# A change to a kernel

A Trainium2 kernel in raw Bass. Each change is traced through the code before it is run; then its result is given, and at the end why.

## The inputs

From the reference program:

~~~python
D_MODEL = 1024
BATCH = 1
SEQ = 2048
DEPTH = 1
DEC_BATCH = 8
DEC_SEQ = 4
PAST_LEN = 8192
PAGE_SIZE = 128
HEAD_DIM = 64
MIX_WIDTH = D_MODEL
N_HEADS_SB = (MIX_WIDTH // HEAD_DIM) // 2
N_HEADS_DIL = MIX_WIDTH // HEAD_DIM - N_HEADS_SB
W_SB = N_HEADS_SB * HEAD_DIM
W_DIL = N_HEADS_DIL * HEAD_DIM
DILATIONS = ((128, 1), (512, 4), (2048, 16))
W_MAX = max(w for w, _ in DILATIONS)
ROT_DIM = HEAD_DIM // 4
ROPE_THETA = 500000.0
Q_BLOCK = 128
PLE_DIM = 256
SB_BIAS_INIT = -8.0
EPS = 1e-6
kernel_name = "hymba_stickbreak_dilated_decoder_step"
_drawn_inputs = setup_inputs
def setup_inputs(seed: int = 0) -> dict:
    key = jax.random.key(seed)
    ks = jax.random.split(key, 24)
    f32 = jnp.float32
    n_pages = PAST_LEN // PAGE_SIZE
    n_used = DEC_BATCH * n_pages
    n_phys = n_used + max(1, n_used // 4)
    n_buf = min(W_MAX, PAST_LEN)
    nrm = lambda k, shp, sc=1.0: jax.random.normal(k, shp, f32) * sc
    page_table = jax.random.permutation(ks[0], n_phys)[:n_used].reshape(DEC_BATCH, n_pages).astype(jnp.int32)
    return {
        "x_prompt": nrm(ks[1], (BATCH, SEQ, D_MODEL)),
        "x_sample": nrm(ks[2], (DEC_BATCH, DEC_SEQ, D_MODEL)),
        "cache_k_sb": nrm(ks[3], (DEPTH, n_phys, PAGE_SIZE, N_HEADS_SB, HEAD_DIM)),
        "cache_v_sb": nrm(ks[4], (DEPTH, n_phys, PAGE_SIZE, N_HEADS_SB, HEAD_DIM)),
        "cache_k_win": nrm(ks[5], (DEPTH, DEC_BATCH, n_buf, N_HEADS_DIL, HEAD_DIM)),
        "cache_v_win": nrm(ks[6], (DEPTH, DEC_BATCH, n_buf, N_HEADS_DIL, HEAD_DIM)),
        "page_table": page_table,
        "p_prompt": nrm(ks[7], (DEPTH, BATCH, SEQ, PLE_DIM)),
        "p_sample": nrm(ks[8], (DEPTH, DEC_BATCH, DEC_SEQ, PLE_DIM)),
        "attn_norm": 1.0 + nrm(ks[9], (DEPTH, D_MODEL), 0.02),
        "w_in": nrm(ks[10], (DEPTH, D_MODEL, 4 * MIX_WIDTH), D_MODEL ** -0.5),
        "sb_bias": SB_BIAS_INIT + nrm(ks[18], (DEPTH, N_HEADS_SB), 0.1),
        "q_norm_dil": 1.0 + nrm(ks[11], (DEPTH, HEAD_DIM), 0.02),
        "k_norm_dil": 1.0 + nrm(ks[12], (DEPTH, HEAD_DIM), 0.02),
        "out_norm_sb": 1.0 + nrm(ks[13], (DEPTH, W_SB), 0.02),
        "out_norm_dil": 1.0 + nrm(ks[14], (DEPTH, W_DIL), 0.02),
        "w_out": nrm(ks[15], (DEPTH, MIX_WIDTH, D_MODEL), MIX_WIDTH ** -0.5),
        "w_ple": nrm(ks[16], (DEPTH, PLE_DIM, D_MODEL), PLE_DIM ** -0.5),
        "w_ple_gate": nrm(ks[17], (DEPTH, D_MODEL, D_MODEL), D_MODEL ** -0.5),
    }
def setup_inputs(seed=0):
    import zlib
    import numpy as np
    out = dict(_drawn_inputs(seed))
    spreads = {}
    factors = {'attn_norm': 2.82,
     'q_norm_dil': 8.0,
     'k_norm_dil': 3.121,
     'out_norm_sb': 8.0,
     'out_norm_dil': 8.0}
    for name, (base, spread) in spreads.items():
        noise = np.random.default_rng([zlib.crc32(name.encode()), seed]).standard_normal(out[name].shape)
        drawn = base * np.exp(spread * noise) if base else spread * noise
        out[name] = __import__('jax').numpy.asarray(drawn.astype(out[name].dtype))
    for name, factor in factors.items():
        out[name] = (out[name] * factor).astype(out[name].dtype)
    return out
~~~

## The kernel

This version passes the check below. Parts that the changes do not touch are left out, as marked.

~~~python
import math
import concourse.bass as bass
from concourse import mybir
from contextlib import ExitStack
F32 = mybir.dt.float32
F32R = mybir.dt.float32r
I32 = mybir.dt.int32
ALU = mybir.AluOpType
ACT = mybir.ActivationFunctionType
AX = mybir.AxisListType
P = 128
D = 1024
SEQ = 2048
DEC_B, DEC_S = 8, 4
NS = DEC_B * DEC_S
H, DH = 8, 64
W = H * DH
PAIRS = H // 2
# ... lines 19 to 22 left out
TILES = SEQ // P
KC = D // P
# ... lines 25 to 28 left out
class Mem:
# ... lines 30 to 40 left out
    def sem(self, name):
        self.used.append(self.nc.alloc_semaphore(name=f"{self.tag}_{name}"))
        return self.used[-1]
    def sems(self, name, n):
        return [self.sem(f"{name}{i}") for i in range(n)]
# ... lines 46 to 49 left out
def flat(ap):
    n = len(ap.shape)
    if n == 5:
        return ap.rearrange("a b s h d -> (a b s) (h d)")
    return ap
def hold(eng, sem, value):
    eng.wait_ge(sem, value)
    if not isinstance(value, int):
        eng.sem_inc(TICK[0], 1)
TICK = [None]
def steps(eng, body):
    for item in (0, 1, 2):
        body(item, item % 2, item // 2)
    with eng.Fori(1, TILES // 2 - 1) as o:
        body(1 + 2 * o, 1, o)
        body(2 + 2 * o, 0, o + 1)
    for item in (TILES - 1, TILES):
        body(item, item % 2, item // 2)
def following(item, slot, use):
    return item + 1, 1 - slot, use + slot
def first(item):
# ... lines 71 to 83 stand in the diff
    C0 = half * GROUPS * W
    C1 = GROUPS * W
    QK_STEPS = 6
    ctx = ExitStack()
    with ctx:
# ... lines 89 to 103 left out
        else:
            x_in = m.sb("x_in", [P, 2, D])
            junk = m.sb("junk", [P, D])
            ident = m.sb("ident", [P, P])
            ps_T = m.ps("ps_T", [P, 2, 512])
        ps_G = m.ps("ps_G", [P, GROUPS, 512])
        w_loaded = m.sems("w_loaded", 4)
        w_hi_done = m.sem("w_hi_done")
        w_split = m.sem("w_split")
        consts = m.sem("consts")
        norm_loaded = m.sem("norm_loaded")
        mhalf_set = m.sem("mhalf_set")
        x_loaded = m.sems("x_loaded", 2)
        grp_done = m.sem("grp_done")
        evacuated = m.sem("evacuated")
        stored = [m.sems(f"stored{g}_", 2) for g in range(GROUPS)]
# ... lines 120 to 156 left out
        def loaded(eng, c):
            if c < AHEAD:
                eng.wait_ge(ahead_loaded[c], 16)
            else:
                eng.wait_ge(w_loaded[c % 4], 16 * ((c - AHEAD) // 4 + 1))
        def kept(item, slot):
            n = rows_of(item)
            by_chunk = "p (c r) -> p c r"
            hi, lo, scale = t["xT_hi"][bass.ts(item, P), :], t["xT_lo"][bass.ts(item, P), :], t["x_scale"][bass.ts(item, P), :]
# ... lines 166 to 170 left out
        def _(sp):
# ... lines 172 to 174 left out
            if not mixer_b:
                sp.dma_start(ident[:, :], t["ident"][:, :]).then_inc(consts, 16)
# ... lines 177 to 186 left out
            if mixer_b:
                for i, n in enumerate(("q_norm_dil", "k_norm_dil")):
                    sp.dma_start(g_qk[:, i, :], t[n][0:1, :].to_broadcast([P, DH])).then_inc(consts, 16)
                sp.dma_start(rope[:, :, :], t["rope"].rearrange("n p r -> p n r")).then_inc(consts, 16)
            def load(item, slot):
                n = rows_of(item)
                sp.dma_start(x_in[0:n, slot, :], x_p[bass.ts(item - 1, P), :]).then_inc(x_loaded[slot], 16)
            def body(item, slot, use):
# ... lines 195 to 201 stand in the diff
                                .then_inc(ahead_loaded[c], 16)
                if not last(item) and mixer_b:
# ... lines 204 to 233 left out
        def _(pool):
            nc.gpsimd.memset(mhalf[:, :], -0.5).then_inc(mhalf_set, 1)
            hold(pool, mhalf_set, 1)
            def rms(item, slot, use):
# ... lines 238 to 242 left out
                nc.gpsimd.tensor_scalar(stat[0:n, slot, 1:2], stat[0:n, slot, 0:1], 1.0 / D, EPS,
                                        ALU.mult, ALU.add).then_inc(mean_done, 1)
# ... lines 245 to 271 left out
        def _(dve):
            dve.wait_ge(norm_loaded, 16)
            def split(c):
                k, cols = c // 2, slice((c % 2) * D, (c % 2 + 1) * D)
# ... lines 276 to 279 left out
            def low_parts(item, slot, use):
# ... lines 281 to 283 left out
                for b in range(2):
                    dve.wait_ge(hi_done, 2 * item + b + 1)
                    src = ps_T[:, b, :].rearrange("p (c r) -> p c r", r=P)[:, :, 0:n]
# ... lines 287 to 331 left out
        def _(act):
            load_exp_ln_table(nc, act)
            act.wait_ge(norm_loaded, 16)
            def high_w(c):
                k, cols = c // 2, slice((c % 2) * D, (c % 2 + 1) * D)
# ... lines 337 to 339 left out
            def high_parts(item, slot, use):
# ... lines 341 to 346 left out
                for b in range(2):
                    act.wait_ge(x_turned, 2 * item + b + 1)
                    src = ps_T[:, b, :].rearrange("p (c r) -> p c r", r=P)[:, :, 0:n]
                    nc.scalar.activation(xT_hi[:, slot, 4 * b:4 * b + 4, 0:n], src, ACT.Copy).then_inc(hi_done, 1)
            def body(item, slot, use):
# ... lines 352 to 356 left out
                for g in range(GROUPS):
# ... lines 358 to 361 left out
                    nc.scalar.activation(out[0:n, slot, g * W:(g + 1) * W], ps_G[0:n, g, :], ACT.Copy,
                                         scale=stat[0:n, slot, r:r + 1]).then_inc(evacuated, 1)
# ... lines 364 to 380 left out
        def _(pe):
            def turn(item, slot, use):
# ... lines 383 to 392 left out
            def body(item, slot, use):
# ... lines 394 to 398 left out
                if first(item):
                    for k in range(KC):
                        pe.wait_ge(w_split, 2 * k + 2)
                        for g in range(GROUPS):
                            cols = slice(g * W, (g + 1) * W)
# ... lines 404 to 414 left out
                for g in range(GROUPS):
                    if not first(item):
                        pe.wait_ge(evacuated, GROUPS * item - GROUPS + g + 1)
                    for k in range(KC):
                        cols = slice(g * W, (g + 1) * W)
# ... lines 420 to 426 left out
                    if g == 1 and not last(item) and not mixer_b:
                        turn(*following(item, slot, use))
            if not mixer_b:
                pe.wait_ge(consts, 16)
                turn(0, 0, 0)
            steps(pe, body)
def stick_breaking_prompt(nc, t, held, pair_loaded, dil_qk_loaded):
    QT = 512 // P
    NQ = TILES // QT
    STEPS = []
    for Q in range(NQ):
        for s in range(QT * Q + QT):
# ... lines 439 to 445 stand in the diff
        return (g // NP,) + STEPS[g % NP]
    def first_col(g):
        p, Q, j, s = step(g)
        return max(0, j - QT * Q) * P
    def diagonal(g):
        p, Q, j, s = step(g)
        return j >= QT * Q
    def scaled_to(g):
# ... lines 454 to 480 stand in the diff
        ident = m.sb("ident", [P, P])
        ident_r = m.sb("ident_r", [P, P], F32R)
# ... lines 483 to 494 left out
        qk_in = held[:, :].rearrange("p (a n d) -> p a n d", a=2, d=P)
        v_all = m.sb("v_all", [P, TILES, W])
        T_hi = m.sb("T_hi", [P, 2, 2, SEQ], F32R)
        T_lo = m.sb("T_lo", [P, 2, 2, SEQ], F32R)
        el = m.sb("el", [P, 2, 2, 512])
        sp_ = m.sb("sp", [P, 2, 2, 512])
# ... lines 501 to 503 left out
        E = m.sb("E", [P, 3, 512])
        LE = m.sb("LE", [P, 2, 512])
        acc = m.sb("acc", [P, 2, 512])
        o_out = m.sb("o_out", [P, 2, TILES, P])
# ... lines 508 to 518 stand in the diff
        z_done = m.sem("z_done")
        exp_done = m.sem("exp_done")
        ln_done = m.sem("ln_done")
# ... lines 522 to 527 left out
        a_done = m.sem("a_done")
        av_done = m.sem("av_done")
        L_read = m.sem("L_read")
        acc_done = m.sem("acc_done")
# ... lines 532 to 553 stand in the diff
            else:
# ... lines 555 to 575 stand in the diff
                sp.dma_start(o_rows[:, tiles, (PAIRS - 1) * P:PAIRS * P],
                             o_out[:, (PAIRS - 1) % 2, tiles, :]).then_inc(o_stored, 16)
            sp.wait_ge(o_stored, 16 * (PAIRS - 1 + NQ))
        @block.gpsimd
        def _(pool):
            nc.gpsimd.memset(zeros[:, :], 0.0).then_inc(zeroed, 1)
            nc.gpsimd.memset(lift[:, :], 0.0).then_inc(zeroed, 1)
            pool.wait_ge(zeroed, 2)
            for r in range(0, P, 32):
                nc.gpsimd.memset(lift[r:r + 1, :], 1.0).then_inc(zeroed, 1)
            def high(g):
                c, b = first_col(g), g % 2
                for h in range(2):
                    pool.wait_ge(sp_done, 2 * g + h + 1)
# ... lines 590 to 602 stand in the diff
            dve.wait_ge(zeroed, 6)
            nc.vector.tensor_copy(lift_r[:, :], lift[:, :]).then_inc(set_up, 1)
            nc.vector.tensor_scalar(later_r[:, :], suffix[:, 0, :], -NEG, None, ALU.mult).then_inc(set_up, 1)
            dve.wait_ge(set_up, 5)
            nc.vector.tensor_tensor(bias_lo[:, :], bias[:, :], bias_hi[:, :].bitcast(F32), ALU.subtract).then_inc(set_up, 1)
            dve.wait_ge(set_up, 6)
            for h in range(2):
                for n, part in enumerate((bias_hi, bias_lo)):
                    r = slice(h * DH + 32 * n, h * DH + 32 * n + 32)
                    nc.vector.tensor_copy(bias_at[r, :], part[r, h:H:2].bitcast(F32)).then_inc(set_up, 1)
            dve.wait_ge(set_up, 10)
            for h in range(2):
                nc.vector.tensor_copy(all_r[:, h, (1 - h) * DH:(2 - h) * DH], zeros[:, 0:DH]).then_inc(set_up, 1)
# ... lines 616 to 626 stand in the diff
                    dve.wait_ge(ln_done, g + 1)
                if g >= 2:
                    dve.wait_ge(lo_done, 2 * g + h - 3)
                nc.vector.scalar_tensor_tensor(out=sp_[:, b, h, c:512], in0=Z[:, z(g), h, c:512], scalar=LINEAR,
                                               in1=el[:, b, h, c:512], op0=ALU.max, op1=ALU.min).then_inc(sp_done, 1)
            def low(g, h):
                c, b = first_col(g), g % 2
                dve.wait_ge(hi_done, 2 * g + h + 1)
                nc.vector.tensor_tensor(sp_lo[:, b, h, c:512], sp_[:, b, h, c:512],
                                        sp_hi[:, b, h, c:512].bitcast(F32), ALU.subtract).then_inc(lo_done, 1)
            def scale(g):
                p, Q, j, s = step(g)
                c, c0 = first_col(g), 512 if s == 0 else first_col(g - 1)
                dve.wait_ge(av_done, g + 1)
                if s == 0 and NQ * p + Q >= 2:
                    dve.wait_ge(o_turned, NQ * p + Q - 1)
                if c < c0:
                    op = nc.vector.tensor_copy(acc[:, Q % 2, c:c0], L[:, c:c0])
                if c0 < 512:
                    dve.wait_ge(E_done, scaled_to(g))
                    op = nc.vector.tensor_tensor(LE[:, g % 2, c0:512], L[:, c0:512], E[:, g % 3, c0:512], ALU.mult)
                op.then_inc(L_read, 1)
            def add(g):
                p, Q, j, s = step(g)
                if s > 0:
                    c0 = first_col(g - 1)
                    dve.wait_ge(L_read, g + 1)
                    if scaled_to(g) > 1:
# ... lines 655 to 692 stand in the diff
                if g >= 2:
                    act.wait_ge(sp_done, 2 * g - 2)
                nc.scalar.activation(el[:, g % 2, :, c:512], Z[:, z(g), :, c:512], ACT.Exp).then_inc(exp_done, 1)
            def ln(g):
                c = first_col(g)
                act.wait_ge(exp_done, g + 1)
                nc.scalar.activation(el[:, g % 2, :, c:512], el[:, g % 2, :, c:512], ACT.Ln, bias=1.0).then_inc(ln_done, 1)
            def weights(g):
                c = first_col(g)
                act.wait_ge(sum_done, 2 * g + 2)
                if g >= 2:
                    act.wait_ge(av_done, g - 1)
                nc.scalar.activation(a[:, g % 2, :, c:512], Z[:, z(g), :, c:512], ACT.Exp).then_inc(a_done, 1)
            def left(g):
                c0 = first_col(g - 1)
                act.wait_ge(total_done, totals_to(g - 1))
# ... lines 709 to 750 stand in the diff
                    nc.tensor.matmul(Z[:, z(g), h, c:512], lift_r[r, :], bias_row[r, p, c:512], start=True, stop=False,
                                     skip_group_check=True)
                if diagonal(g):
                    for h in range(2):
                        nc.tensor.matmul(Z[:, z(g), h, c:c + P], ident_r[:, :], later_r[:, :], start=False, stop=False,
                                         skip_group_check=True)
                for n, (kt, qt) in enumerate(((T_hi, T_hi), (T_lo, T_hi), (T_hi, T_lo))):
                    for h in range(2):
                        r = slice(h * DH, (h + 1) * DH)
                        mm = nc.tensor.matmul(Z[:, z(g), h, c:512], kt[r, p % 2, 1, keys], qt[r, p % 2, 0, qs],
                                              start=False, stop=(n == 2), skip_group_check=True)
                        if n == 2:
# ... lines 763 to 768 stand in the diff
                                     stop=False, skip_group_check=True)
                for h in range(2):
                    pe.wait_ge(lo_done, 2 * g + h + 1)
                    nc.tensor.matmul(Z[:, z(g), h, c:512], suf_r[:, :], sp_lo[:, b, h, c:512], start=False,
                                          stop=True, skip_group_check=True).then_inc(sum_done, 1)
            def totals(g):
                c, b, (p, Q, j, s) = first_col(g), g % 2, step(g)
                if j == 0:
                    return
                if scaled_to(g) > 0:
                    pe.wait_ge(E_done, scaled_to(g))
                for n, part in enumerate((sp_hi, sp_lo)):
                    for h in range(2):
                        mm = nc.tensor.matmul(total[:, c:512], all_r[:, h, :], part[:, b, h, c:512],
                                              start=(s == 0 and n == 0 and h == 0), stop=(j == 1 and n == 1 and h == 1),
                                              skip_group_check=True)
                mm.then_inc(total_done, 1)
            def weigh(g):
                c, (p, Q, j, s) = first_col(g), step(g)
                if p == 0 and s == 0 and Q < 2:
                    pe.wait_ge(v_loaded[Q], 16)
                pe.wait_ge(a_done, g + 1)
                if g > 0:
                    pe.wait_ge(L_read, g)
                for h in range(2):
# ... lines 794 to 817 stand in the diff
        sp.dma_start(view[:, i, :, :], src.rearrange("(n p) c -> p n c", p=P)[:, :, p * P:(p + 1) * P]).then_inc(loaded, 16)
def paged_constants(held):
    C, views, at = H * DEC_S, {}, 0
    for name, rows, shape in (("ident", P, (P,)), ("own", P, (W,)), ("pick", P, (DEC_S,)), ("newer", P, (P,)),
# ... lines 822 to 824 left out
        view = held[0:rows, at:at + size]
        views[name] = view.rearrange("p (a b) -> p a b", a=shape[0]) if len(shape) == 2 else view
        at += size
    return views
def load_paged_constants(sp, t, held, loaded):
    v = paged_constants(held)
    sp.dma_start(v["qk_new"][:, 0, :], t["q_sb_s"]).then_inc(loaded, 16)
    sp.dma_start(v["qk_new"][:, 1, :], flat(t["k_sb_s"])).then_inc(loaded, 16)
    sp.dma_start(v["v_new"], flat(t["v_sb_s"])).then_inc(loaded, 16)
    for name, src in (("ident", "ident"), ("own", "own_head4"), ("pick", "pick4"), ("newer", "newer"), ("every", "every"),
                      ("spread", "spread"), ("fresh", "fresh")):
        sp.dma_start(v[name], t[src]).then_inc(loaded, 16)
    for c in range(P // DEC_S):
        h = c % H
        sp.dma_start(v["bias"][c * DEC_S:(c + 1) * DEC_S, :], t["sb_bias"][0:1, h:h + 1].to_broadcast([DEC_S, 1])) \
            .then_inc(loaded, 16)
def dilated_prompt(nc, t, held, dil_qk_loaded, paged_loaded):
    DILS = (1, 4, 16)
# ... lines 843 to 847 left out
    NI = len(ITEMS)
    G = NI * PAIRS
    FILLS = 8
    CLOSES = [br == 2 or x % 4 == 2 for br, x in ITEMS]
    GROUPS = sum(CLOSES)
# ... lines 853 to 880 left out
    with ctx:
        m = Mem(nc, ctx, "dil")
        ident = m.sb("ident", [P, P])
# ... lines 884 to 888 left out
        T_hi = m.sb("T_hi", [P, 2, 2, SEQ], F32R)
        T_lo = m.sb("T_lo", [P, 2, 2, SEQ], F32R)
# ... lines 891 to 896 left out
        o_out = m.sb("o_out", [P, 2, TILES, P])
        Z = m.ps("Z", [P, 4, 512])
        ps_T = m.ps("ps_T", [P, 2, 512])
        O = m.ps("O", [P, 512])
        OB = m.ps("OB", [P, 512])
        ident_loaded = m.sem("ident_loaded")
        masks_loaded = m.sem("masks_loaded")
        consts_r = m.sem("consts_r")
        v_loaded = m.sems("v_loaded", 2)
        qk_odd_loaded = m.sem("qk_odd_loaded")
        turned = m.sem("turned")
        turn_hi = m.sem("turn_hi")
        turn_lo = m.sem("turn_lo")
# ... lines 910 to 917 left out
        o_turned = m.sem("o_turned")
# ... lines 919 to 928 left out
        def _(sp):
            sp.dma_start(ident[:, :], t["ident"][:, :]).then_inc(ident_loaded, 16)
            def load_v(b):
                p, br = b // NB, b % NB
                cols, runs = slice(p * P, (p + 1) * P), TILES // DILS[br]
# ... lines 934 to 951 left out
        def _(pool):
            def store(b):
                p, br = b // NB, b % NB
                cols, runs = slice(p * P, (p + 1) * P), TILES // DILS[br]
# ... lines 956 to 971 left out
        def _(dve):
# ... lines 973 to 976 left out
            def low(p, f, src):
                dve.wait_ge(turn_hi, FILLS * p + f + 1)
                cols = slice((f % 4) * 512, (f % 4 + 1) * 512)
# ... lines 980 to 1005 left out
            def put_out(g):
                p, br, x = item(g)
                b, x4 = branch(g), x - x % 4
                dve.wait_ge(o_turned, group(g) + 1)
                dve.wait_ge(inv_done, group(g) + 1)
                if x4 == 0 and b >= 2:
                    dve.wait_ge(stored[b % 2], 2 * 16 * dmas_to(b - 2))
                nc.vector.tensor_tensor(o_out[:, b % 2, x4:x4 + 4, :].rearrange("p n (h d) -> p (n h) d", d=DH),
                                        OB[:, :].rearrange("p (n d) -> p n d", d=DH),
                                        inv[:, group(g) % 2, :, :].rearrange("p n h -> p (n h)").unsqueeze(2)
                                        .to_broadcast([P, 8, DH]), ALU.mult).then_inc(o_scaled, 1)
                if ends(g):
                    dve.wait_ge(ln_done, b + 1)
                    nc.vector.tensor_tensor(lse[:, b % 2, :, :], lse[:, b % 2, :, :], keep[:, b % 2, 0, :, :],
                                            ALU.subtract).then_inc(lse_done, 1)
# ... lines 1021 to 1035 left out
        def _(act):
            load_exp_ln_table(nc, act)
            def high(p, f, src):
                act.wait_ge(turned, FILLS * p + f + 1)
                nc.scalar.activation(T_hi[:, p % 2, f // 4, (f % 4) * 512:(f % 4 + 1) * 512], src, ACT.Copy).then_inc(turn_hi, 1)
# ... lines 1041 to 1045 left out
            def weights(g):
                p, br, x = item(g)
                b, nt = branch(g), count(g)
                w = 512 // nt
                for h in range(2):
                    act.wait_ge(max_done, 2 * g + h + 1)
                    if g >= 2:
                        act.wait_ge(pt_done[h], g - 1)
                    for n in range(nt):
                        cols = slice(n * w, (n + 1) * w)
                        e = nc.scalar.activation(sc[:, g % 2, h, cols], Z[:, 2 * (g % 2) + h, cols], ACT.Exp,
                                                 bias=keep[:, b % 2, 0, x + n, h:h + 1],
                                                 accum_out=keep[:, b % 2, 1, x + n, h:h + 1])
                    e.then_inc(exp_done, 1)
# ... lines 1060 to 1134 left out
            def turn_out(g):
                pe.wait_ge(oT_copied, group(g) + 1)
                for n in range(4):
                    tr = nc.tensor.transpose(OB[:, n * P:(n + 1) * P], oT[:, n * P:(n + 1) * P], ident[:, :])
                tr.then_inc(o_turned, 1)
# ... lines 1140 to 1168 left out
def stick_breaking_sample(nc, t, held, paged_loaded):
    C = H * DEC_S
    NC = 4
    GP = 4
# ... lines 1173 to 1176 left out
    RING = 2 * NC
    LANES = PAGE // GP
    GROUPS = PAGES // GP
    TB = 4
    ctx = ExitStack()
    with ctx:
        m = Mem(nc, ctx, "sbs")
        views = paged_constants(held)
        ident, own, pick, newer, every, spread, bias, fresh, qk_new, v_new = (
            views[n] for n in ("ident", "own", "pick", "newer", "every", "spread", "bias", "fresh", "qk_new", "v_new"))
        every_table = m.sb("every_table", [P, DEC_B * PAGES], I32)
        page_f = m.sb("page_f", [P, DEC_B * GROUPS])
        rows = m.sb("rows", [P, DEC_B * GROUPS], I32)
# ... lines 1190 to 1203 left out
        sp_ = m.sb("sp", [P, CK])
# ... lines 1205 to 1212 left out
        Z = m.ps("Z", [P, 512])
        AT = m.ps("AT", [P, 512])
# ... lines 1215 to 1227 left out
        k_loaded = m.sems("k_loaded", RING)
        v_loaded = m.sems("v_loaded", RING)
# ... lines 1230 to 1242 left out
        a_done = m.sem("a_done")
# ... lines 1244 to 1419 left out
            def weights(n):
                act.wait_ge(arg_done, n + 1)
                nc.scalar.activation(a[:, :], a[:, :], ACT.Exp).then_inc(a_done, 1)
# ... lines 1423 to 1500 left out
            def weigh(n):
                b, s = n // NSB, n % NSB
                for j in range(NC):
                    q = NC * n + j
                    pe.wait_ge(v_loaded[q % RING], 16 * (q // RING + 1))
                pe.wait_ge(aT_copied, n + 1)
                if s == 0:
                    if b > 0:
                        pe.wait_ge(o_masked, b)
                    nc.tensor.matmul(O[0:C, :], aT_new[:, b, :], v_new[:, :], start=True, stop=False)
                for i in range(GP):
                    for j in range(NC):
                        mm = nc.tensor.matmul(O[j * C:(j + 1) * C, :], aT[:, i, j * C:(j + 1) * C], v_ring[:, (NC * n + j) % RING, i, :],
                                              start=(s == 0 and i == 0 and j > 0), stop=(s == NSB - 1 and i == GP - 1))
                mm.then_inc(av_done, 1)
# ... lines 1516 to 1553 left out
def dilated_sample(nc, t):
    C = H * DEC_S
    E = 4
    STEPS = DEC_B // E
    NA = 512 // P
# ... lines 1559 to 1561 left out
    with ctx:
        m = Mem(nc, ctx, "dls")
        ident = m.sb("ident", [P, P])
# ... lines 1565 to 1584 left out
        F = m.ps("F", [P, 512])
        O = m.ps("O", [P, 512])
        R = m.ps("R", [P, 512])
        consts = m.sem("consts")
# ... lines 1589 to 1593 left out
        k_loaded = m.sems("k_loaded", E)
        v_loaded = m.sems("v_loaded", 2)
        v_new_loaded = m.sem("v_new_loaded")
        turned = m.sem("turned")
# ... lines 1598 to 1676 left out
            def weights(st):
                dve.wait_ge(consts, 16 * 4)
                dve.wait_ge(scored, 2 * st + 2)
                if st > 0:
                    dve.wait_ge(p_turned, st)
                nc.vector.tensor_tensor(s[:, 0:1024], Sc[:, :, :].rearrange("p a c -> p (a c)"), mask[:, 0:1024], ALU.add)
                nc.vector.tensor_tensor(s[:, 1024:KEYS], F[:, 0:DEC_S], mask[:, 1024:KEYS], ALU.add).then_inc(masked, 1)
                dve.wait_ge(masked, st + 1)
                nc.vector.tensor_reduce(stat[:, st, 0:1], s[:, :], AX.X, ALU.max, negate=True).then_inc(max_done, 1)
                dve.wait_ge(exp_done, st + 1)
                nc.vector.tensor_tensor(s[:, :], s[:, :], count[:, :], ALU.mult).then_inc(counted, 1)
                dve.wait_ge(counted, st + 1)
                nc.vector.tensor_reduce(stat[:, st, 1:2], s[:, :], AX.X, ALU.add).then_inc(summed, 1)
                dve.wait_ge(summed, st + 1)
                nc.vector.reciprocal(stat[:, st, 2:3], stat[:, st, 1:2]).then_inc(inv_done, 1)
                dve.wait_ge(p_turned, st + 1)
                nc.vector.tensor_copy(pT[:, NA:NT, :], ps_T[:, 1, :].rearrange("p (n c) -> p n c", c=P)).then_inc(p_copied[1], 1)
# ... lines 1694 to 1795 left out
def merge(nc, t):
    PC = PLE // P
    N = TILES + 1
    ctx = ExitStack()
    with ctx:
# ... lines 1801 to 1821 left out
        ident = m.sb("ident", [P, P])
        T = m.ps("T", [P, 2, 512])
# ... lines 1824 to 1826 left out
        consts = m.sem("consts")
# ... lines 1828 to 2097 left out
            def high(i, hi, hi_done, turned):
                n = rows_of(i)
                for b in range(2):
                    act.wait_ge(turned, 2 * i + b + 1)
                    src = T[:, b, :].rearrange("p (c r) -> p c r", r=P)[:, :, 0:n]
                    nc.scalar.activation(hi[:, 4 * b:4 * b + 4, 0:n], src, ACT.Copy).then_inc(hi_done, 1)
# ... lines 2104 to 2235 left out
def build(nc, t):
# ... lines 2237 to 2243 left out
    with nc.semaphore("tick") as tick:
        TICK[0] = tick
        ahead_loaded = [nc.alloc_semaphore(name=f"ahead_loaded{c}") for c in range(4)]
        pair_loaded = [nc.alloc_semaphore(name=f"pair_loaded{x}") for x in range(4)]
        dil_qk_loaded = nc.alloc_semaphore(name="dil_qk_loaded")
        paged_loaded = nc.alloc_semaphore(name="paged_loaded")
        with nc.sbuf_tensor("held", [P, 2 * TILES * P], F32) as held:
# ... lines 2251 to 2279 left out
    before = np.where(k >= q, 0.0, NEG)
# ... lines 2281 to 2301 left out
    entry, new_tok = np.arange(NS)[None, None, :] // DEC_S, np.arange(NS)[None, None, :] % DEC_S
# ... lines 2303 to 2323 left out
~~~

## The check

Each version is built for the chip and then run in the instruction-level simulator with its race detector on. The run must end, and the outputs must be finite and agree with the reference within bounds. A version can fail by a data race, a semaphore race, a deadlock, NaN or inf, wrong values, a read of memory that it has not written, or a refusal by the build. The simulator fills memory that was never written with NaN and refuses most reads of bytes that still belong to an earlier tile.

## Change 1, to the kernel above

~~~diff
--- before.py
+++ after.py
@@ -71,13 +71,12 @@
     return isinstance(item, int) and item == 0
 def last(item):
     return isinstance(item, int) and item == TILES
-def load_prompt_pair(sp, t, held, p, loaded):
+def load_prompt_quarter(sp, t, held, p, Q, loaded):
     qk_in = held[:, :].rearrange("p (a n d) -> p a n d", a=2, d=P)
-    rows = [r.rearrange("(n p) c -> p n c", p=P) for r in (t["q_sb"], flat(t["k_sb_p"]))]
-    for n in range(2):
-        tiles = slice(n * TILES // 2, (n + 1) * TILES // 2)
-        for i in range(2):
-            sp.dma_start(qk_in[:, i, tiles, :], rows[i][:, tiles, p * P:(p + 1) * P]).then_inc(loaded[2 * i + n], 16)
+    tiles = slice(Q * TILES // 4, (Q + 1) * TILES // 4)
+    for i, src in enumerate((t["q_sb"], flat(t["k_sb_p"]))):
+        rows = src.rearrange("(n p) c -> p n c", p=P)
+        sp.dma_start(qk_in[:, i, tiles, :], rows[:, tiles, p * P:(p + 1) * P]).then_inc(loaded[Q], 16)
 def project(nc, t, half, held, ahead_loaded, pair_loaded):
     mixer_b = half == 1
     GROUPS = 4
@@ -195,7 +194,8 @@
                 n = rows_of(item)
                 if isinstance(item, int) and item == TILES - 1:
                     if mixer_b:
-                        load_prompt_pair(sp, t, held, 0, pair_loaded)
+                        for Q in range(4):
+                            load_prompt_quarter(sp, t, held, 0, Q, pair_loaded)
                     else:
                         for c in range(4):
                             sp.dma_start(next_rows[:, c, :], w_rows[:, c // 2, C1 + (c % 2) * D:C1 + (c % 2 + 1) * D]) \
@@ -439,7 +439,9 @@
             STEPS.append((Q, QT * Q + QT - 1 - s, s))
     NP = len(STEPS)
     G = NP * PAIRS
-    FILLS = 4
+    NALL = NQ * PAIRS
+    EARLY = 2
+    PIECES = 3
     ZS = 3
     LINEAR = 30.0
     def step(g):
@@ -454,27 +456,29 @@
         return g + 1 - NQ * (g // NP) - sum(x[2] == 0 for x in STEPS[:g % NP + 1])
     def totals_to(g):
         return g + 1 - NQ * (g // NP) - sum(x[1] == 0 for x in STEPS[:g % NP + 1])
-    def closing(p, Q):
-        return NP * p + max(n for n, x in enumerate(STEPS) if x[0] == Q)
-    FILL_AT = {}
-    for p in range(PAIRS):
-        for f in range(FILLS):
-            FILL_AT.setdefault(0 if p == 0 else NP * (p - 1) + 8 * (f + 1), []).append(("fill", p, f))
-    TURN_AT = {closing(p, Q) + 5: ("turn", p, Q) for p in range(PAIRS) for Q in range(NQ)}
-    SLOTS = []
-    for g in range(G):
-        SLOTS += FILL_AT.get(g, [])
-        if g in TURN_AT:
-            SLOTS.append(TURN_AT[g])
-        SLOTS.append(("step", g, None))
-    K = len(SLOTS)
-    SLOTS.append(("turn", PAIRS - 1, NQ - 1))
-    SLOT = {x: n % ZS for n, x in enumerate(SLOTS)}
-    TAKEN_FROM = {x: SLOTS[n - ZS] for n, x in enumerate(SLOTS) if n >= ZS}
+    def quarter(g):
+        return NQ * step(g)[0] + step(g)[1]
+    def closing(n):
+        return NP * (n // NQ) + max(i for i, x in enumerate(STEPS) if x[0] == n % NQ)
     def z(g):
-        return SLOT["step", g, None]
-    def entry(k):
-        return SLOTS[k] if 0 <= k < K else (None, None, None)
+        return g % ZS
+    def fills_to(n):
+        return min(n, EARLY) if n <= EARLY else EARLY + PIECES * (n - EARLY)
+    def fill_at(g):
+        p, Q, j, s = step(g)
+        n = quarter(g) + EARLY
+        if s >= PIECES or n >= NALL:
+            return None
+        t0 = QT * (n % NQ)
+        a, b = ((0, 1), (1, 3), (3, 4))[s]
+        return fills_to(n) + s, n // NQ, t0 + a, t0 + b
+    def fill_cols(g):
+        c = first_col(g)
+        p, piece_p, a, b = fill_at(g)
+        return slice(c - (b - a) * P, c)
+    def turn_at(g):
+        n = quarter(g) - EARLY
+        return n if step(g)[3] == 0 and n >= 0 else None
     ctx = ExitStack()
     with ctx:
         m = Mem(nc, ctx, "sbp")
@@ -508,11 +512,11 @@
         Z = m.ps("Z", [P, ZS, 2, 512])
         total = m.ps("total", [P, 512])
         L = m.ps("L", [P, 512])
+        ident_loaded = m.sem("ident_loaded")
         consts = m.sem("consts")
         zeroed = m.sem("zeroed")
         set_up = m.sem("set_up")
         v_loaded = m.sems("v_loaded", 2)
-        q_loaded, k_loaded = pair_loaded[0:2], pair_loaded[2:4]
         turned = m.sem("turned")
         turn_hi = m.sem("turn_hi")
         turn_lo = m.sem("turn_lo")
@@ -532,22 +536,15 @@
         o_turned = m.sem("o_turned")
         o_copied = m.sem("o_copied")
         o_stored = m.sem("o_stored")
-        q_rows = t["q_sb"].rearrange("(n p) c -> p n c", p=P)
-        k_rows = flat(t["k_sb_p"]).rearrange("(n p) c -> p n c", p=P)
         v_rows = flat(t["v_sb_p"]).rearrange("(n p) c -> p n c", p=P)
         o_rows = t["o_sb"].rearrange("(n p) c -> p n c", p=P)
         block = ctx.enter_context(nc.Block())
-        def wait_free(eng, entry):
-            last_use = TAKEN_FROM.get(entry)
-            if last_use is None:
+        def wait_free(eng, g):
+            if g < ZS:
+                if g > 0:
+                    eng.wait_ge(turn_lo, g)
                 return
-            kind, x, y = last_use
-            if kind == "step":
-                eng.wait_ge(a_done, x + 1)
-            elif kind == "fill":
-                eng.wait_ge(turn_lo, FILLS * x + y + 1)
-            else:
-                eng.wait_ge(o_copied, NQ * x + y + 1)
+            eng.wait_ge(a_done, g - ZS + 1)
         def wait_split_read(eng, g):
             if step(g)[2] == 0:
                 eng.wait_ge(sum_done, 2 * g + 2)
@@ -555,21 +552,23 @@
                 eng.wait_ge(total_done, totals_to(g))
         @block.sync
         def _(sp):
-            sp.dma_start(ident[:, :], t["ident"][:, :]).then_inc(consts, 16)
+            sp.dma_start(ident[:, :], t["ident"][:, :]).then_inc(ident_loaded, 16)
             sp.dma_start(suffix[:, :, :], t["suffix"].rearrange("a p c -> p a c")).then_inc(consts, 16)
             sp.dma_start(bias[:, :], t["sb_bias"][0:1, :].to_broadcast([P, H])).then_inc(consts, 16)
-            for p in range(PAIRS):
-                if p > 0:
-                    sp.wait_ge(turned, FILLS * p)
-                    load_prompt_pair(sp, t, held, p, pair_loaded)
-                if p == 0:
-                    for n, tiles in enumerate((slice(0, QT), slice(QT, TILES))):
-                        sp.dma_start(v_all[:, tiles, :], v_rows[:, tiles, :]).then_inc(v_loaded[n], 16)
-                else:
-                    sp.wait_ge(o_copied, NQ * p)
-                    sp.dma_start(o_rows[:, :, (p - 1) * P:p * P], o_out[:, (p - 1) % 2, :, :]).then_inc(o_stored, 16)
-            sp.wait_ge(turned, FILLS * PAIRS)
-            load_dilated_qk(sp, t, held, 0, dil_qk_loaded)
+            for n, tiles in enumerate((slice(0, QT), slice(QT, TILES))):
+                sp.dma_start(v_all[:, tiles, :], v_rows[:, tiles, :]).then_inc(v_loaded[n], 16)
+            for n in range(NALL):
+                if n + NQ < NALL:
+                    sp.wait_ge(turned, fills_to(n + 1))
+                    load_prompt_quarter(sp, t, held, (n + NQ) // NQ, n % NQ, pair_loaded)
+                if n + NQ == NALL:
+                    sp.wait_ge(turned, fills_to(NALL))
+                    load_dilated_qk(sp, t, held, 0, dil_qk_loaded)
+                done = n - 2 * EARLY
+                if done >= 0 and done % NQ == NQ - 1:
+                    p = done // NQ
+                    sp.wait_ge(o_copied, done + 1)
+                    sp.dma_start(o_rows[:, :, p * P:(p + 1) * P], o_out[:, p % 2, :, :]).then_inc(o_stored, 16)
             for Q in range(NQ):
                 sp.wait_ge(o_copied, NQ * (PAIRS - 1) + Q + 1)
                 tiles = slice(QT * Q, QT * Q + QT)
@@ -590,13 +589,12 @@
                     if g >= 2:
                         wait_split_read(pool, g - 2)
                     nc.gpsimd.tensor_copy(sp_hi[:, b, h, c:512], sp_[:, b, h, c:512]).then_inc(hi_done, 1)
-            for k in range(-2, K):
-                kind, g, _ = entry(k + 2)
-                if kind == "step":
-                    high(g)
+            for g in range(G):
+                high(g)
         @block.vector
         def _(dve):
-            dve.wait_ge(consts, 48)
+            dve.wait_ge(consts, 32)
+            dve.wait_ge(ident_loaded, 16)
             nc.vector.tensor_copy(suf_r[:, :], suffix[:, 0, :]).then_inc(set_up, 1)
             nc.vector.tensor_copy(bias_hi[:, :], bias[:, :]).then_inc(set_up, 1)
             nc.vector.tensor_copy(ident_r[:, :], ident[:, :]).then_inc(set_up, 1)
@@ -616,11 +614,17 @@
                 nc.vector.tensor_copy(all_r[:, h, h * DH:(h + 1) * DH], suffix[:, 1, 0:DH]).then_inc(set_up, 1)
             for p in range(PAIRS):
                 nc.vector.tensor_scalar(bias_row[:, p, :], zeros[:, :], bias_at[:, p:p + 1], None, ALU.add).then_inc(set_up, 1)
-            def fill(p, f):
-                dve.wait_ge(turn_hi, FILLS * p + f + 1)
-                cols = slice(f % 2 * 1024, f % 2 * 1024 + 1024)
-                nc.vector.tensor_tensor(T_lo[:, p % 2, f // 2, cols], Z[:, SLOT["fill", p, f], :, :].rearrange("p a b -> p (a b)"),
-                                        T_hi[:, p % 2, f // 2, cols].bitcast(F32), ALU.subtract).then_inc(turn_lo, 1)
+            def first_fill(n):
+                dve.wait_ge(turn_hi, n + 1)
+                cols = slice(n * 512, (n + 1) * 512)
+                nc.vector.tensor_tensor(T_lo[:, 0, :, cols], Z[:, n + 1, :, :], T_hi[:, 0, :, cols].bitcast(F32),
+                                        ALU.subtract).then_inc(turn_lo, 1)
+            def fill(g):
+                e, p, a, b = fill_at(g)
+                dve.wait_ge(turn_hi, e + 1)
+                cols = slice(a * P, b * P)
+                nc.vector.tensor_tensor(T_lo[:, p % 2, :, cols], Z[:, z(g), :, fill_cols(g)],
+                                        T_hi[:, p % 2, :, cols].bitcast(F32), ALU.subtract).then_inc(turn_lo, 1)
             def softplus(g, h):
                 c, b = first_col(g), g % 2
                 if h == 0:
@@ -655,38 +659,41 @@
                         dve.wait_ge(acc_done, scaled_to(g) - 1)
                     nc.vector.tensor_tensor(acc[:, Q % 2, c0:512], acc[:, Q % 2, c0:512], LE[:, g % 2, c0:512],
                                             ALU.add).then_inc(acc_done, 1)
-            for k in range(-2, K):
-                (kind, g, _), (new, x, y) = entry(k), entry(k + 2)
-                weighed = g - 1 if kind == "step" and g > 0 else None
-                if new == "fill":
-                    fill(x, y)
-                if new == "step":
+            for n in range(EARLY):
+                first_fill(n)
+            for k in range(-2, G):
+                x = k + 2
+                if x < G:
                     softplus(x, 0)
                     softplus(x, 1)
-                if weighed is not None:
-                    scale(weighed)
-                if new == "step":
+                    if fill_at(x) is not None:
+                        fill(x)
+                if k > 0:
+                    scale(k - 1)
+                if x < G:
                     low(x, 0)
                     low(x, 1)
-                if weighed is not None:
-                    add(weighed)
+                if k > 0:
+                    add(k - 1)
             scale(G - 1)
             add(G - 1)
         @block.scalar
         def _(act):
             load_exp_ln_table(nc, act)
-            def fill(p, f):
-                act.wait_ge(turned, FILLS * p + f + 1)
-                cols = slice(f % 2 * 1024, f % 2 * 1024 + 1024)
-                nc.scalar.activation(T_hi[:, p % 2, f // 2, cols], Z[:, SLOT["fill", p, f], :, :].rearrange("p a b -> p (a b)"),
-                                     ACT.Copy).then_inc(turn_hi, 1)
-            def put_out(p, Q):
-                act.wait_ge(o_turned, NQ * p + Q + 1)
+            def first_fill(n):
+                act.wait_ge(turned, n + 1)
+                nc.scalar.activation(T_hi[:, 0, :, n * 512:(n + 1) * 512], Z[:, n + 1, :, :], ACT.Copy).then_inc(turn_hi, 1)
+            def fill(g):
+                e, p, a, b = fill_at(g)
+                act.wait_ge(turned, e + 1)
+                nc.scalar.activation(T_hi[:, p % 2, :, a * P:b * P], Z[:, z(g), :, fill_cols(g)], ACT.Copy).then_inc(turn_hi, 1)
+            def put_out(n, slot):
+                p, Q = n // NQ, n % NQ
+                act.wait_ge(o_turned, n + 1)
                 if Q == 0 and p > 1:
                     act.wait_ge(o_stored, 16 * (p - 1))
-                nc.scalar.activation(o_out[:, p % 2, QT * Q:QT * Q + QT, :],
-                                     Z[:, SLOT["turn", p, Q], 0, :].rearrange("p (n d) -> p n d", d=P),
-                                     ACT.Copy).then_inc(o_copied, 1)
+                nc.scalar.activation(o_out[:, p % 2, QT * Q:QT * Q + QT, :].rearrange("p (b n) d -> p b (n d)", b=2),
+                                     Z[:, slot, :, 0:2 * P], ACT.Copy).then_inc(o_copied, 1)
             def exp(g):
                 c = first_col(g)
                 act.wait_ge(z_done, 2 * g + 2)
@@ -709,42 +716,57 @@
                 if g >= 3:
                     act.wait_ge(L_read, g - 2)
                 nc.scalar.activation(E[:, g % 3, c0:512], total[:, c0:512], ACT.Exp).then_inc(E_done, 1)
-            for k in range(-2, K):
-                (kind, g, _), (new, x, y) = entry(k), entry(k + 2)
-                if new == "fill":
-                    fill(x, y)
-                if new == "turn":
-                    put_out(x, y)
-                if new == "step":
+            for n in range(EARLY):
+                first_fill(n)
+            for k in range(-2, G):
+                x = k + 2
+                if x < G:
                     exp(x)
-                if kind == "step":
-                    weights(g)
-                if new == "step":
+                    if turn_at(x) is not None:
+                        put_out(turn_at(x), z(x))
+                    if fill_at(x) is not None:
+                        fill(x)
+                if k >= 0:
+                    weights(k)
+                if x < G:
                     ln(x)
-                if kind == "step" and g + 1 < G and step(g + 1)[3] > 0:
-                    left(g + 1)
-            put_out(PAIRS - 1, NQ - 1)
+                if 0 <= k < G - 1 and step(k + 1)[3] > 0:
+                    left(k + 1)
+                if x == G:
+                    put_out(NALL - 2, z(G))
+            put_out(NALL - 1, z(G + 1))
         @block.tensor
         def _(pe):
-            def fill(p, f):
-                wait_free(pe, ("fill", p, f))
-                pe.wait_ge((q_loaded if f < 2 else k_loaded)[f % 2], 16 * p + 16)
-                for n in range(8):
-                    tr = nc.tensor.transpose(Z[:, SLOT["fill", p, f], n // 4, n % 4 * P:n % 4 * P + P],
-                                             qk_in[:, f // 2, 8 * (f % 2) + n, :], ident[:, :])
+            def first_fill(n):
+                pe.wait_ge(pair_loaded[n], 32)
+                for i in range(2):
+                    for x in range(QT):
+                        tr = nc.tensor.transpose(Z[:, n + 1, i, x * P:(x + 1) * P], qk_in[:, i, QT * n + x, :], ident[:, :])
                 tr.then_inc(turned, 1)
-            def turn_out(p, Q):
-                wait_free(pe, ("turn", p, Q))
-                pe.wait_ge(acc_done, scaled_to(closing(p, Q)))
-                for n in range(QT):
-                    tr = nc.tensor.transpose(Z[:, SLOT["turn", p, Q], 0, n * P:(n + 1) * P], acc[:, Q % 2, n * P:(n + 1) * P],
-                                             ident[:, :])
+            def fill(g):
+                e, p, a, b = fill_at(g)
+                pe.wait_ge(pair_loaded[a // QT], 32 * (p + 1))
+                at = fill_cols(g).start
+                for i in range(2):
+                    for x in range(a, b):
+                        c = at + (x - a) * P
+                        tr = nc.tensor.transpose(Z[:, z(g), i, c:c + P], qk_in[:, i, x, :], ident[:, :])
+                tr.then_inc(turned, 1)
+            def turn_out(n, slot):
+                pe.wait_ge(acc_done, scaled_to(closing(n)))
+                for x in range(QT):
+                    tr = nc.tensor.transpose(Z[:, slot, x // 2, x % 2 * P:(x % 2 + 1) * P],
+                                             acc[:, n % 2, x * P:(x + 1) * P], ident[:, :])
                 tr.then_inc(o_turned, 1)
             def score(g):
                 c, (p, Q, j, s) = first_col(g), step(g)
-                wait_free(pe, ("step", g, None))
-                if g % NP == 0:
-                    pe.wait_ge(turn_lo, FILLS * p + FILLS)
+                wait_free(pe, g)
+                if turn_at(g) is not None:
+                    turn_out(turn_at(g), z(g))
+                if fill_at(g) is not None:
+                    fill(g)
+                if s == 0:
+                    pe.wait_ge(turn_lo, fills_to(quarter(g) + 1))
                 keys, qs = slice(j * P, (j + 1) * P), slice(Q * 512 + c, Q * 512 + 512)
                 for h in range(2):
                     r = slice(h * DH, (h + 1) * DH)
@@ -763,6 +785,8 @@
                             mm.then_inc(z_done, 1)
             def sums(g):
                 c, b = first_col(g), g % 2
+                if fill_at(g) is not None:
+                    pe.wait_ge(turn_lo, fill_at(g)[0] + 1)
                 for h in range(2):
                     pe.wait_ge(hi_done, 2 * g + h + 1)
                     nc.tensor.matmul(Z[:, z(g), h, c:512], suf_r[:, :], sp_hi[:, b, h, c:512], start=False,
@@ -794,24 +818,25 @@
                     mm = nc.tensor.matmul(L[h * DH:(h + 1) * DH, c:512], v_all[:, j, p * P + h * DH:p * P + (h + 1) * DH],
                                           a[:, g % 2, h, c:512], start=True, stop=True, skip_group_check=True)
                 mm.then_inc(av_done, 1)
-            pe.wait_ge(consts, 48)
-            for k in range(-2, K):
-                (kind, g, _), (new, x, y) = entry(k), entry(k + 2)
-                if new == "fill":
-                    fill(x, y)
-                if new == "turn":
-                    turn_out(x, y)
-                if new == "step":
-                    if x == 0:
-                        pe.wait_ge(set_up, 14 + PAIRS)
+            pe.wait_ge(ident_loaded, 16)
+            for n in range(EARLY):
+                first_fill(n)
+            pe.wait_ge(set_up, 14 + PAIRS)
+            for k in range(-2, G):
+                x = k + 2
+                if x < G:
                     score(x)
-                if kind == "step":
-                    sums(g)
-                    totals(g)
-                    if g > 0:
-                        weigh(g - 1)
+                elif x == G:
+                    wait_free(pe, G)
+                    turn_out(NALL - 2, z(G))
+                if k >= 0:
+                    sums(k)
+                    totals(k)
+                    if k > 0:
+                        weigh(k - 1)
             weigh(G - 1)
-            turn_out(PAIRS - 1, NQ - 1)
+            wait_free(pe, G + 1)
+            turn_out(NALL - 1, z(G + 1))
 def load_dilated_qk(sp, t, buf, p, loaded):
     view = buf[:, :].rearrange("p (a n d) -> p a n d", a=2, d=P)
     for i, src in enumerate((t["q_dl"], flat(t["k_win_p"]))):
~~~

### Trace

1. Hunks in order.
 - `load_prompt_quarter`: held is loaded by quarter, q and k DMAs both on `loaded[Q]`.
 - `project`: calls it four times.
 - Constants: EARLY=2, PIECES=3, NALL=16. The slot table becomes `g % ZS`; helpers `fills_to`, `fill_at`, `fill_cols`, `turn_at` appear.
 - `ident_loaded` is new; `q_loaded`/`k_loaded` go.
 - `wait_free` is reduced to `turn_lo`/`a_done`.
 - SP: a loop over 16 quarters.
 - Pool: plain loop.
 - DVE, ACT, PE: `first_fill`, `fill`, `put_out`, `turn_out`. Transposes now share the Z banks of a step.
 - `sums`: a `turn_lo` wait.
 - Tail: two turn-outs.

2. Loading semaphores. Each `pair_loaded[Q]` gets 2 x 16 per pair and waits ask 32 or `32 * (p + 1)`, so both DMAs are needed. Can pair p+1's load satisfy pair p's wait? SP issues it after `turned >= fills_to(n + 1)`. For n=0 that is 1, for n=2 it is 5, for n=3 it is 8. Those transposes come after the PE's wait on the same semaphore, and are also the last readers of that quarter of held. Both the count and the overwrite are ordered.

3. Fill numbering. STEPS has 4+8+12+16=40 entries, G=160. `fills_to` gives 0,1,2,5,8,11,...; `fills_to(16)`=44. Step g=0 (quarter 0, s=0): n=2, e=2, tiles 8..9. g=1: e=3, tiles 9..11. g=2: e=4, tiles 11..12. g=4 (quarter 1): e=5, tiles 12..13. The last fills, at quarter 13, have e=41,42,43. The numbers are contiguous and in program order on PE, ACT and DVE, so one counter each suffices.

4. Do transposed columns hit the score's columns? s=0: j-4Q=3, c=384, `fill_cols` is 256:384. s=1: c=256, cols 0:256. s=2: c=128, cols 0:128. `turn_out` at s=0 writes 0:256 of both banks. Score, exp, ln and weights all use `c:512`. All disjoint.

5. Does the score's `start=True` destroy the transposes that precede it in the same bank? The Trainium skill's PSUM page says `first_mm` clears written bits over the bank, not data. ACT and DVE only read those columns afterwards and nothing accumulates on them. The score's own columns get their bits from the bias matmul, so the later `start=False` matmuls add as before. Values hold.

6. Bank collisions: sharing a bank needs the engines kept apart by bank, not column. PE order in `score(g)` is turn_out, fill, score matmuls. ACT calls `exp(x)` first, waiting `z_done >= 2g+2`, and only then put_out and fill, so PE has left both banks. DVE's `softplus(x, 0)` waits `ln_done`, and ln(x) follows ACT's fill and put_out in the strict FIFO; DVE's fill comes after. PE's next write to these banks is `sums(g)`, with `pe.wait_ge(turn_lo, fill_at(g)[0] + 1)`. ACT's next read of the slot is `weights(g)`, after `sum_done`. Nobody overlaps.

7. Quarters 14 and 15 have a turn (12, 13) but no fill, so `sums` lacks that wait. Does put_out's read still precede it? `hi_done` comes from Pool after `sp_done`, DVE needed `ln_done >= g+1`, and ln is behind put_out on ACT. The code already signals only on the last of several in-order ops (`op.then_inc(L_read, 1)` covers the copy too). The chain holds.

8. Slot reuse. g>=3 waits `a_done >= g-2`, i.e. weights(g-3); before it came sum_done, turn_lo and put_out of g-3. g=1 and 2 reuse the first_fill slots 1 and 2, with `turn_lo >= 1` and `>= 2`. g=0 uses slot 0, which is untouched. Reuse is covered.

9. T_hi/T_lo before reads. score(0) waits turn_lo>=1, score(4) >=2, score(12) >=5 (fills at g=0,1,2), score(24) >=8 (g=4,5,6). Quarter 4 (pair 1) is filled at g=12..14 into `T[:,1]`. Keys for Q are tiles up to 4Q+3, all in quarters <= Q. Overwrite: pair 2's quarter 8 is filled during quarter 6 into `T[:,0]`; pair 0 finished at quarter 3, and `turned` follows those matmuls on PE. DVE's T_lo write waits turn_hi. Index i=0 is q and 1 is k, as `qt[r, p % 2, 0, qs]` and `kt[..., 1, keys]` expect.

10. Deadlock at the start. PE first_fill needs `ident_loaded` and `pair_loaded[0..1]`; ACT and DVE answer; `set_up` reaches 5+1+4+4+4=18=14+PAIRS. k=-2: score(0), exp(0), ACT fill(0), ln(0), softplus(0), DVE fill(0). k=0: sums(0) needs turn_lo>=3 from DVE's k=-2 trip. Middle trip: ACT ln(x) stands behind weights(k), which needs sums(k), whose hi/lo and fill date from trip k-2. PE's score(x) does not need ln(x). No cycle.

11. Turns. turn_out(n) at the first step of quarter n+2 waits `scaled_to(closing(n))`. In the tightest case quarter n+1 has four steps, so closing is g-5: added on DVE trip g-4, required on PE trip g-2. DVE's scale at that step waits `o_turned >= NQ*p+Q-1` = n+1, given on trip g-2. acc parity `n % 2` equals `Q % 2` since NQ is even.

12. SP. n=7: turned>=20 (fills at quarter 5), then o_copied>=4 (turn 3, quarter 5 start), store pair 0. n=11: o_copied>=8. n=12: turned>=44, dilated load over held after its last reader. n=15: o_copied>=12, store pair 2. put_out(8) in quarter 10 waits o_stored>=16; put_out(12) in quarter 14 waits 32. Final count is 16*(3+4)=112. Could store 1's increments meet the 16 in part? Store 1 is issued after o_copied>=8, and nothing printed orders it after store 0's completion. The old lines `sp.wait_ge(o_copied, NQ * p)` gave the same gating, and store 0 is issued four quarters earlier (turn 3 against turn 7). On a run, store 0 has long landed. This leaves a small residue of doubt, not a new exposure.

13. Tail. k=158, x=160: a_done>=158, slot 1 (step 157), turn_out(14). ACT's put_out(14) follows weights(158), whose sums(158) comes after that turn. End: a_done>=159, slot 2, turn_out(15) after acc_done of step 159. Slot 0 serves step 159. No clash.

14. Operands. put_out's out view `p (b n) d -> p b (n d)` is [P,2,256], matching `Z[:, slot, :, 0:2*P]`, and tile x=2b+n agrees with `x // 2`, `x % 2`. The local names `a, b` hide the tile `a` only inside the fill functions, which do not use it. `consts` is now two DMAs, waited 32; ident has its own semaphore, waited by both DVE and PE. Left-out lines might still name a removed helper; none printed does.

15. Weighing: no fault was followed to an end. The riskiest new access is the read of transposed columns from banks the same step accumulates in, closed by `pe.wait_ge(turn_lo, fill_at(g)[0] + 1)` and, without a fill, by the ln/softplus/high chain. The forecast is that the version passes, with the o_stored residue and the unseen lines as the remaining doubt.

Verdict before the run: it passes the check (chance of passing: 87 in 100).

### Result

The version failed with a semaphore race.

~~~text
SemaphoreRace: Activation (I-8113) waits for semaphore $135 sbp_o_stored >= 32, which can be met by SP (I-3110) (incremented it to 32) and also by SP (I-3115) (incremented it to 48): on hardware the wait may pass after either.
~~~

## Trying a fix

Activation's wait for `sbp_o_stored >= 32` is in `put_out(12)`, where `16 * (p - 1)` is 32. I-3110 is store 1 and I-3115 is store 2. SP issues store 2 at n=15 after `o_copied` reaches 12, which `put_out(11)` supplies, so it is ordered neither after this wait nor after store 1's increments. Step 12 saw this gap between stores 0 and 1 and dismissed it. The change's `done` schedule set it off: formerly pair 3's load, issued after store 1, fed fills ahead of turn (2, 3), and that likely ordered the increments; now every prompt load precedes store 1. The repair can complete each store before issuing the next; an SP wait does that and also covers `put_out(8)`'s wait for 16.

~~~diff
--- before.py
+++ after.py
@@ -569,4 +569,6 @@
                     p = done // NQ
                     sp.wait_ge(o_copied, done + 1)
+                    if p > 0:
+                        sp.wait_ge(o_stored, 16 * p)
                     sp.dma_start(o_rows[:, :, p * P:(p + 1) * P], o_out[:, p % 2, :, :]).then_inc(o_stored, 16)
             for Q in range(NQ):
~~~

Store p now follows the full count of stores 0 to p-1, so increments to 32 and 48 come after those that the waits for 16 and 32 count. The tail stores follow `o_copied >= 13`, hence the last Activation wait. No deadlock arises: each new wait needs only a store already issued, and no prompt load stands behind the wait for 32. The remaining risk is a second fault hidden by this one, perhaps in the shared Z banks. Chance of passing: 85 in 100.

The patched version passed the check.

The run confirms that completing each store before the next is issued clears the race; it was not run on a chip. The added waits, for 16 and 32, cure the fault on one semaphore. They give up overlap: store 2 need not follow store 1, as they read different halves of `o_out`. The wait for 16 had no failing run of its own, so its need is unproven.

## Why change 1 failed

An increment that a wait did not count, and that could fill the count in place of a counted one, is safe only when ordered after that wait or after the increments that it counted. The Trainium skill's DMA page gives the danger: with two DMAs in flight on one semaphore, a later one's engines can fill the count. Previously pair 3's awaited loads likely protected the wait. On a chip, ACT could overwrite rows still being read, though store 1's four-quarter lead makes that improbable.

The trace in hindsight. Step 12 went wrong. It raised the right question, but for 16 only, never for 32, and closed it on timing: "On a run, store 0 has long landed". An elapsed time orders nothing.

It also claimed that the old `sp.wait_ge(o_copied, NQ * p)` "gave the same gating". Before the change, PE's fills at g=88 to 112 waited for pair 3's loads (`16 * p + 16`) before `turn_out(2, 3)` at g=124 could lead to store 2. With 16 engines and strongly ordered increments, that chain likely protected the wait. Pair 2's fills at g=48 to 72 stood in the same way between store 0 and `turn_out(1, 3)` at g=84, so "not a new exposure" was unsupported for the wait for 16 as well.

Afterwards only `load_dilated_qk` comes between stores 1 and 2 on SP, and no printed line of this block waits for it.

The wait for 16 has the same form, with store 1 gated by `turned` >= 32 and `o_copied` >= 8. The message does not name it, and why is not settled; the patched version covers it too.

To carry over. When DMA issue order is rearranged around stores that share one counting semaphore, check for every wait whether the next store's increments are ordered after that wait or after the increments that it counts, and whether some awaited DMA that used to supply that order has moved away.
